# A change to a kernel

A Trainium2 kernel in Tile for eight cores. Each change is traced through the code before it is run; then its result is given, and at the end why.

## The inputs

From the reference program:

~~~python
D_MODEL = 1024
BATCH = 1
SEQ = 512
DEPTH = 2
CTX_LEN = 256
GRID_W = 64
SGU_HEADS = 4
SGU_HEAD_DIM = 64
SGU_W = SGU_HEADS * SGU_HEAD_DIM
CHUNK = 128
FNET_GROUPS = 4
FNET_GROUP_DIM = 64
FNET_W = FNET_GROUPS * FNET_GROUP_DIM
MLA_HEADS = 4
QK_NOPE_DIM = 128
QK_ROPE_DIM = 64
QK_DIM = QK_NOPE_DIM + QK_ROPE_DIM
V_DIM = 128
Q_LORA = 256
KV_LORA = 128
MLA_W = MLA_HEADS * V_DIM
Q_BLOCK = 128
ROPE_THETA = 10000.0
OFF_U = 0
OFF_V = OFF_U + SGU_W
OFF_F = OFF_V + SGU_W
OFF_Q = OFF_F + FNET_W
OFF_KV = OFF_Q + Q_LORA
OFF_KR = OFF_KV + KV_LORA
IN_W = OFF_KR + QK_ROPE_DIM
MIX_W = SGU_W + FNET_W + MLA_W
N_EXPERTS = 16
EC_FACTOR = 2
D_EXPERT = 512
EPS = 1e-6
kernel_name = "hybrid_dit_sgu_fnet_mla_ecmoe"
_drawn_inputs = setup_float32
def setup_float32(seed: int = 0) -> dict:
    key = jax.random.key(0)
    ks = jax.random.split(key, 22)
    def nrm(k, shape, scale):
        return jax.random.normal(k, shape, jnp.float32) * scale
    return {
        "x": nrm(ks[0], (BATCH, SEQ, D_MODEL), 1.0),
        "c": nrm(ks[1], (BATCH, D_MODEL), 1.0),
        "ctx": nrm(ks[2], (BATCH, CTX_LEN, D_MODEL), 1.0),
        "c_ctx": nrm(ks[3], (D_MODEL,), 1.0),
        "w_ada": nrm(ks[4], (DEPTH, D_MODEL, 6 * D_MODEL), 0.5 * D_MODEL ** -0.5),
        "b_ada": nrm(ks[5], (DEPTH, 6 * D_MODEL), 0.01),
        "w_in": nrm(ks[6], (DEPTH, D_MODEL, IN_W), D_MODEL ** -0.5),
        "sgu_norm": 1.0 + nrm(ks[7], (DEPTH, SGU_W), 0.01),
        "w_sgu": nrm(ks[8], (DEPTH, SGU_HEADS, CHUNK, CHUNK), CHUNK ** -0.5),
        "b_sgu": 1.0 + nrm(ks[9], (DEPTH, SGU_HEADS, CHUNK), 0.01),
        "q_lora_norm": 1.0 + nrm(ks[10], (DEPTH, Q_LORA), 0.01),
        "w_uq": nrm(ks[11], (DEPTH, Q_LORA, MLA_HEADS * QK_DIM), Q_LORA ** -0.5),
        "kv_lora_norm": 1.0 + nrm(ks[12], (DEPTH, KV_LORA), 0.01),
        "w_ukv": nrm(ks[13], (DEPTH, KV_LORA, MLA_HEADS * (QK_NOPE_DIM + V_DIM)), KV_LORA ** -0.5),
        "q_norm": 1.0 + nrm(ks[14], (DEPTH, QK_DIM), 0.01),
        "k_norm": 1.0 + nrm(ks[15], (DEPTH, QK_DIM), 0.01),
        "w_out": nrm(ks[16], (DEPTH, MIX_W, D_MODEL), MIX_W ** -0.5),
        "w_router": nrm(ks[17], (DEPTH, D_MODEL, N_EXPERTS), D_MODEL ** -0.5),
        "w_gate": nrm(ks[18], (DEPTH, N_EXPERTS, D_MODEL, D_EXPERT), D_MODEL ** -0.5),
        "w_up": nrm(ks[19], (DEPTH, N_EXPERTS, D_MODEL, D_EXPERT), D_MODEL ** -0.5),
        "w_down": nrm(ks[20], (DEPTH, N_EXPERTS, D_EXPERT, D_MODEL), D_EXPERT ** -0.5),
    }
def setup_float32(seed=0):
    import zlib
    import numpy as np
    out = dict(_drawn_inputs(seed))
    spreads = {}
    factors = {'ctx': 4.679,
     'b_ada': 4.495,
     'sgu_norm': 8.0,
     'b_sgu': 8.0,
     'q_lora_norm': 8.0,
     'kv_lora_norm': 8.0,
     'q_norm': 8.0,
     'k_norm': 8.0}
    for name, (base, spread) in spreads.items():
        noise = np.random.default_rng([zlib.crc32(name.encode()), seed]).standard_normal(out[name].shape)
        drawn = base * np.exp(spread * noise) if base else spread * noise
        out[name] = __import__('jax').numpy.asarray(drawn.astype(out[name].dtype))
    for name, factor in factors.items():
        out[name] = (out[name] * factor).astype(out[name].dtype)
    return out
def setup_inputs():
    return {k: jnp.asarray(v).astype(jnp.bfloat16) for k, v in setup_float32(0).items()}
~~~

## The kernel

This version passes the check below. Parts that the changes do not touch are left out, as marked.

~~~python
import numpy as np
import concourse.bass as bass
from concourse import mybir
F32, F16, BF, I32 = mybir.dt.float32, mybir.dt.float16, mybir.dt.bfloat16, mybir.dt.int32
ACT = mybir.ActivationFunctionType
ALU = mybir.AluOpType
AX = mybir.AxisListType
GROUPS = [list(range(8))]
CORES = ("core_a", "core_b", "hbm")
GC = 0.7978845608028654
def input_shard_spec():
    return {
# ... lines 13 to 20 left out
def _tables():
# ... lines 22 to 28 left out
    c5, s5 = dft(512, 512 ** -0.5)
# ... lines 30 to 59 left out
    for r in range(8):
        for g in range(2):
            for b in range(2):
                pos = np.full(64, r) if b == 0 else np.arange(64)
                for s in range(2):
                    rows = slice(g * 64 + b * 32 + s * 16, g * 64 + b * 32 + s * 16 + 16)
# ... lines 66 to 71 left out
def kernel(tc, ins, outs):
    nc = tc.nc
    V, S, G, PE = nc.vector, nc.scalar, nc.gpsimd, nc.tensor
# ... lines 75 to 80 left out
    with es:
        cst = es.enter_context(tc.sbuf_pool(name="cst", bufs=1))
# ... lines 83 to 85 left out
        w2 = es.enter_context(tc.sbuf_pool(name="w2", bufs=2))
        sm = es.enter_context(tc.sbuf_pool(name="sm", bufs=4))
        ps = es.enter_context(tc.psum_pool(name="ps", bufs=8))
        es.enter_context(tc.manual_schedule(engines={mybir.EngineType.PE, mybir.EngineType.SP, mybir.EngineType.Pool}))
        def bank(dt=F32):
            n = 512 if dt == F32 else 1024
            return ps.tile([128, n], dt, name="bank", tag="bank")
# ... lines 93 to 113 left out
        crow = cst.tile([16, 128], BF, name="crow")
        load(crow[0:8, :], ins["c"][0, :].rearrange("(t p) -> t p", p=128))
        load(crow[8:16, :], ins["c_ctx"][:].rearrange("(t p) -> t p", p=128))
        id32 = cst.tile([128, 128], F32, name="id32")
# ... lines 118 to 123 left out
        def load_u(l, gate=None):
            d = L[l]
            d["wukv"] = wp.tile([128, 4, 256], BF, name="wukv", tag="wukv")
            if gate is not None:
                G.tensor_copy(d["wukv"][0:1, 0, 0:1], gate)
# ... lines 129 to 131 left out
        def load_in(l, part, gate=None):
# ... lines 133 to 137 left out
            if gate is not None:
                G.tensor_copy(w[0:1, 0, 0:1], gate)
# ... lines 140 to 147 left out
        def load_n(l):
            d = L[l]
            d["sgn"] = st.tile([96, 256], BF, name=f"sgn{l}")
            load(d["sgn"][:], ins["sgu_norm"][l].partition_broadcast(96))
# ... lines 152 to 156 left out
        def load_out(l, half, gate=None):
            d = L[l]
            w = wp.tile([128, 4, 1024], BF, name="wout", tag=f"wout{half}")
            d[f"wout{half}"] = w
            if gate is not None:
                G.tensor_copy(w[0:1, 0, 0:1], gate)
            load(w[:], ins["w_out"][l].rearrange("(t p) f -> p t f", p=128)[:, half * 4:half * 4 + 4, :])
        def load_r(l):
            d = L[l]
            d["wr"] = st.tile([128, 8, 16], BF, name=f"wr{l}")
            load(d["wr"][:], ins["w_router"][l].rearrange("(t p) e -> p t e", p=128))
        def load_moe(l, e, which, gate=None):
            d = L[l]
            for w in which:
                nm, src = {"g": ("wg", ins["w_gate"]), "u": ("wu", ins["w_up"]), "d": ("wd", ins["w_down"])}[w]
                a = mp.tile([128, 4, 1024] if w == "d" else [128, 8, 512], BF, name=nm, tag=nm)
                if gate is not None:
                    G.tensor_copy(a[0:1, 0, 0:1], gate)
                    gate = None
                load(a[:], src[l, e].rearrange("(t p) f -> p t f", p=128))
                d[nm + str(e)] = a
# ... lines 178 to 180 left out
        vrow = cst.tile([10, 128], BF, name="vrow")
# ... lines 182 to 185 left out
        rrow = cst.tile([4, 64], BF, name="rrow")
        load(rrow[0:2, :], ins["q_norm"][:, 128:192])
        load(rrow[2:4, :], ins["k_norm"][:, 128:192])
        rope = cst.tile([128, 192], F32, name="rope")
        load(rope[:], tabs["rope"][bass.ds(pid, 1), :, :].rearrange("o p f -> (o p) f"))
        mhalf = cst.tile([128, 4], F32, name="mhalf")
        G.memset(mhalf[:], -0.5)
        ones = cst.tile([128, 1], BF, name="ones")
# ... lines 194 to 202 stand in the diff
            V.memset(oneh[:, h, h:h + 1], 1.0)
        qrz = [cst.tile([128, 2, 2, 128], F16, name=f"qrz{i}") for i in range(2)]
        for q in qrz:
            G.memset(q[:], 0.0)
        def stage_s(l):
            d = L[l]
            d["wst"] = st.tile([64, 4, 4, 128], BF, name="wst", tag="part1" if l == 0 else "rx4")
            G.memset(d["wst"][:], 0.0)
            if l == 0:
                d["wsct"] = st.tile([32, 4, 2, 128], BF, name="wsct", tag="vC")
                G.memset(d["wsct"][:], 0.0)
        stage_s(0)
        def gelu2(x, shape, tag):
            a = w2.tile(shape, F32, name="g_a", tag=tag + "a", bufs=1)
            S.activation(a[:], x, ACT.Square, scale=(0.044715 * GC) ** 0.5)
            V.scalar_tensor_tensor(a[:], a[:], GC, x, ALU.add, ALU.mult)
            S.activation(a[:], a[:], ACT.Tanh)
            V.scalar_tensor_tensor(a[:], a[:], 1.0, x, ALU.add, ALU.mult)
            return a
        def warm(n):
            b = bank()
            for _ in range(n):
                PE.matmul(b[:].rearrange("p (a f) -> p a f", a=4), id16[:], id16[:].unsqueeze(1).to_broadcast([128, 4, 128]), start=True, stop=True)
        def conds(nt):
            return [(0, 0, 64)] + ([(1, 64, 96)] if nt == 96 else [])
        def row_bcast(b, nt, eps):
            r = sm.tile([128, 1], F32, name="rcol", tag="rcol")
# ... lines 230 to 232 left out
            rsq = sm.tile([128, 1], F32, name="rsq", tag="rsq")
            G.tensor_tensor(rsq[0:nt, :], r[0:nt, :], r[0:nt, :], ALU.mult)
            rbs = w2.tile([128, 96], F32, name="rb", tag="rb")
            S.copy(rbs[:, 0:nt], b2[:, 0:nt])
# ... lines 237 to 245 left out
        def normalize(xv, rb, nt):
            t_ = w2.tile([128, 8, 96], F32, name="xn", tag="xn", bufs=1)
            for hb in range(2):
                V.tensor_tensor(t_[:, hb * 4:hb * 4 + 4, 0:nt], xv[hb], rb[0][:, 0:nt].unsqueeze(1).to_broadcast([128, 4, nt]), ALU.mult)
            return t_
        def modulate(xv, rb, mod, part, nt, lo, xn=None):
            t_ = xn
            if xn is None:
                t_ = w2.tile([128, 8, 96], F32, name="xn", tag="xn", bufs=1)
                for hb in range(2):
                    for t, c0, c1 in conds(nt):
                        sc = mod[:, (part + 1) * 8 + hb * 4:(part + 1) * 8 + hb * 4 + 4, t:t + 1].to_broadcast([128, 4, c1 - c0])
                        V.tensor_tensor(t_[:, hb * 4:hb * 4 + 4, c0:c1], xv[hb][:, :, c0:c1], sc, ALU.mult)
            hh = w2.tile([128, 8, 96], F16, name="hh", tag="hh", bufs=1)
            hl = w2.tile([128, 8, 96], F16, name="hl", tag="hl", bufs=1) if lo else None
            chunks = ((V, 0, 3), (G, 6, 8), (V, 3, 6))
            rb, rbs = rb[0], rb[1]
            for eng, a, z in chunks:
                h = t_[:, a:z, 0:nt]
                if xn is None:
                    eng.tensor_tensor(h, h, (rb if eng is V else rbs)[:, 0:nt].unsqueeze(1).to_broadcast([128, z - a, nt]), ALU.mult)
                else:
                    for t, c0, c1 in conds(nt):
                        sc = mod[:, (part + 1) * 8 + a:(part + 1) * 8 + z, t:t + 1].to_broadcast([128, z - a, c1 - c0])
                        eng.tensor_tensor(t_[:, a:z, c0:c1], t_[:, a:z, c0:c1], sc, ALU.mult)
                for t, c0, c1 in conds(nt):
                    sh = mod[:, part * 8 + a:part * 8 + z, t:t + 1].to_broadcast([128, z - a, c1 - c0])
                    o = t_ if lo else hh
                    eng.tensor_tensor(o[:, a:z, c0:c1], t_[:, a:z, c0:c1], sh, ALU.add)
                if lo:
                    S.copy(hh[:, a:z, 0:nt], h)
# ... lines 277 to 280 left out
        id_bf = cst.tile([128, 128], BF, name="id_bf")
        V.tensor_copy(id_bf[:], id32[:])
        id16 = cst.tile([128, 128], F16, name="id16")
        V.tensor_copy(id16[:], id32[:])
        csil = w2.tile([16, 128], F32, name="csil", tag="sqn64", bufs=1)
        S.activation(csil[:], crow[:], ACT.Tanh, scale=0.5)
        V.scalar_tensor_tensor(csil[:], csil[:], 1.0, crow[:], ALU.add, ALU.mult)
        cb = bank()
        PE.transpose(cb[:, 0:16], csil[:], id32[0:16, 0:16])
        chl = cst.tile([128, 8, 2, 2], F16, name="chl")
# ... lines 291 to 293 left out
        def ada_mine(l):
            bb = bank()
            brf = w2.tile([6, 128], F32, name="brf", tag="gu64a", bufs=1)
            S.copy(brf[:], brow[l][:])
            PE.transpose(bb[:, 0:6], brf[:], id32[0:6, 0:6])
            bcol = sm.tile([128, 6], F32, name="bcol", tag="bcol")
            S.copy(bcol[:], bb[:, 0:6])
# ... lines 301 to 307 left out
            V.tensor_tensor(mine[:], pv[:, :, 0, :], bcol[:].unsqueeze(2).to_broadcast([128, 6, 2]), ALU.add)
            V.tensor_tensor(mine[:], mine[:], pv[:, :, 1, :], ALU.add)
            return mine
        def ada_recv(cc, sem, mod, mine):
            inc = cc.remote_dma_broadcast_einops(mod[:].rearrange("p (r i) t -> p r (i t)", r=8), mine[:].rearrange("p i t -> p (i t)"),
                                                 remote_sem=sem, repeat="R p f -> S p R f")
            cc.wait_inc(sem, inc, acquire=[mod[:]])
        def ada_fix(mod):
            for part in (1, 4):
                V.tensor_scalar(mod[:, part * 8:part * 8 + 8, :], mod[:, part * 8:part * 8 + 8, :], 1.0, None, ALU.add)
# ... lines 318 to 328 left out
        with tc.collective(replica_groups=GROUPS, shared_outs=[mod[:]], sems=1) as cc:
            ada_recv(cc, cc.sems[0], mod, mine0)
# ... lines 331 to 333 left out
        sel = cst.tile([4, 384], F16, name="sel")
        load(sel[:], tabs["sel"][:, :])
        ind = cst.tile([4, 256], F16, name="ind")
        load(ind[:], tabs["ind"][:, :])
        dft = cst.tile([128, 640], F16, name="dft")
        load(dft[:], tabs["dft"][bass.ds(pid, 1), :, :].rearrange("o p f -> (o p) f"))
        fblk = cst.tile([128, 256], F16, name="fblk")
        load(fblk[:], tabs["fblk"][:, :])
# ... lines 342 to 347 stand in the diff
        S.copy(rrf[:, 0, :].rearrange("p (g f) -> p g f", g=2), rrow[:].unsqueeze(1).to_broadcast([4, 2, 64]))
        for g in range(2):
            dv = rrf[:, 1, g * 64:(g + 1) * 64].rearrange("p (b s i) -> p b s i", b=2, s=2)
            sv = rrow[:].rearrange("p (b s i) -> p b s i", b=2, s=2)
            for s in range(2):
                S.copy(dv[:, :, s, :], sv[:, :, 1 - s, :])
# ... lines 354 to 357 left out
        vcol = cst.tile([128, 20], F32, name="vcol")
        S.copy(vcol[:, 0:18], b[:, 0:18])
# ... lines 360 to 374 left out
        def prep_qr(l, eng):
            d = L[l]
            wqr = d["wqr"] = wp.tile([128, 2, 2, 256], BF, name="wqr", tag="wqr")
            for kt in range(2):
                qs = d["wuq"][:, kt, :, 128:192]
                eng.tensor_copy(wqr[:, kt, 0, :].rearrange("p (h f) -> p h f", h=4), qs)
                dv = wqr[:, kt, 1, :].rearrange("p (h b s i) -> p h b s i", h=4, b=2, s=2)
                sv = qs.rearrange("p h (b s i) -> p h b s i", b=2, s=2)
                for s in range(2):
                    eng.tensor_copy(dv[:, :, :, s, :], sv[:, :, :, 1 - s, :])
        def prep_u(l):
# ... lines 386 to 390 left out
            S.copy(wukT[:].rearrange("p h f -> p (h f)"), b[:, 0:512])
# ... lines 392 to 397 left out
        def prep_s(l):
# ... lines 399 to 401 left out
            for h in range(4):
                S.copy(wst[:, h, :, bass.ds((pids // 2) * 32, 32)], wv[:, h])
# ... lines 404 to 409 left out
            S.copy(wsT[:].rearrange("p h j f -> p (h j f)"), b[:])
            if l == 0:
                wsct = d["wsct"]
                wv = d["wsc"][:].rearrange("p h (q j) -> p h j q", j=2)
                for h in range(4):
                    S.copy(wsct[:, h, :, bass.ds((pids // 4) * 64, 64)], wv[:, h])
# ... lines 416 to 421 left out
                S.copy(wcT[:].rearrange("p h j f -> p (h j f)"), b[:, 0:256])
        def ag_rows(cc, sem, dst, src, p0, p1, j):
            inc = cc.remote_dma_broadcast_einops(dst[:], src[p0:p1, :].rearrange_multi_partition("(p j) f -> p j f", j=j),
                                                 remote_sem=sem, repeat="R p j f -> S (R p) j f")
            cc.wait_inc(sem, inc, acquire=[dst[:]])
        for l in range(2):
            last = l == 1
            d = L[l]
            TQ = 64 if last else 96
# ... lines 431 to 435 left out
            if l == 0:
                prep_qr(0, G)
# ... lines 438 to 440 left out
            tokk = st.tile([96, 128], F16, name="tokk", tag="tokk")
            rkm = st.tile([4, 2, 96], F16, name="rkm", tag="rkm")
            tokv = st.tile([96, 512], F16, name="tokv", tag="tokv")
# ... lines 444 to 447 left out
            vX = st.tile([128, 4, 512], F16, name="vX", tag="rx4")
            vC = st.tile([128, 2, 512], F16, name="vC", tag="vC")
            win1 = d["win1"]
            bvf, bu = bank(), bank()
            sets = [(0, 64)] + ([] if last else [(64, 32)])
            QA, QR, RQ = [], qrz, []
            cc_ = tc.collective(replica_groups=GROUPS, shared_outs=[aT[:], aK[:], kX[:], kC[:], vX[:]] + ([] if last else [vC[:]]), sems=6)
            cc = cc_.__enter__()
            s0, s1, s2, s3, s4, s5 = cc.sems
# ... lines 457 to 459 left out
            def proj(o, w, n):
                for i, hx in enumerate((hh, hl)):
                    for dt in range(8):
                        PE.matmul(o, w(dt), hx[:, dt, 0:n], start=dt == 0 and i == 0, stop=dt == 7 and i == 1)
# ... lines 464 to 470 stand in the diff
            proj(bkr[0][:, 0:96], lambda dt: d["wkr"][:, dt, 0:128], 96)
            bms = bank()
            PE.matmul(bms[0:96, 0:1], sqk[:], onesk[:], start=True, stop=True)
# ... lines 474 to 480 stand in the diff
            bks = bank()
            PE.transpose(bks[:, 0:96], bc(rkc0[:], [96, 128]), id32[0:96, 0:96])
            msgT = st.tile([128, 4, 96], F16, name="msgT", tag="msgT")
            ck = w2.tile([128, 96], F32, name="ck", tag="ck", bufs=1)
            V.tensor_tensor(kr[:, 1, :], bkr[1][:, 0:96], rt[:, 3, :], ALU.mult)
            V.tensor_tensor(ck[:], ckp[:], bks[:, 0:96], ALU.mult)
            V.tensor_tensor(kr[:, 0, :], kr[:, 0, :], kr[:, 1, :], ALU.add)
            V.tensor_copy(msgT[:, 0, :], ck[:])
            S.copy(msgT[:, 2, :], kr[:, 0, :])
# ... lines 490 to 492 left out
            i0 = cc.remote_dma_broadcast_einops(aT[:], msgT[:].rearrange("p a n -> p (a n)"), remote_sem=s0, repeat="R p f -> S p R f")
            cc.wait_inc(s0, i0, acquire=[aT[:]])
            qh = w2.tile([128, 2, 96], F16, name="qh", tag="qh", bufs=1)
            ql = w2.tile([128, 2, 96], F16, name="ql", tag="ql", bufs=1)
            sqp = w2.tile([128, 2, 96], BF, name="sqp", tag="sqp", bufs=1)
            def q_split(kt):
                col = vcol[:, l * 2 + kt:l * 2 + kt + 1]
                S.activation(qh[:, kt, 0:TQ], bq[kt][:, 0:TQ], ACT.Copy, scale=col)
                V.scalar_tensor_tensor(ql[:, kt, 0:TQ], bq[kt][:, 0:TQ], col, qh[:, kt, 0:TQ], ALU.mult, ALU.subtract)
            bkn = bank()
            for h in range(4):
                PE.matmul(bkn[:, h * 96:(h + 1) * 96], d["wukv"][:, h, 0:128], msgT[:, 0, :], start=True, stop=True)
            btk = bank(F16)
# ... lines 506 to 519 stand in the diff
            PE.matmul(brk[0:96, 0:4], sqr_[0:64, :], oneh[0:64, 4, :], start=False, stop=True)
            rkc = sm.tile([96, 4], F32, name="rkc", tag="rkc", bufs=1)
            S.copy(rkc[:], brk[0:96, 0:4])
            pw(rkc[:], rkc[:], 1e-6, False)
            bqn, bqr = bank(), bank()
            for h in range(4):
                k = 0
                for qx in (qh, ql):
                    for kt in range(2):
                        PE.matmul(bqn[:, h * 96:h * 96 + TQ], d["wuq"][:, kt, h, 0:128], qx[:, kt, 0:TQ], start=k == 0, stop=k == 3)
                        k += 1
            for o in range(2):
                for hp in range(2):
                    k = 0
                    for qx in (qh, ql):
                        for kt in range(2):
                            c0 = (o * 2 + hp) * 96
                            PE.matmul(bqr[:, c0:c0 + TQ], d["wqr"][:, kt, o, hp * 128:(hp + 1) * 128], qx[:, kt, 0:TQ], start=k == 0, stop=k == 3)
# ... lines 538 to 549 left out
            V.tensor_tensor(ra[:, :, 0:TQ], qrv[:, 0, :, :], rt[:, 0, 0:TQ].unsqueeze(1).to_broadcast([128, 2, TQ]), ALU.mult)
            V.tensor_tensor(rb_[:, :, 0:TQ], qrv[:, 1, :, :], rt[:, 1, 0:TQ].unsqueeze(1).to_broadcast([128, 2, TQ]), ALU.mult)
            V.tensor_tensor(ra[:, :, 0:TQ], ra[:, :, 0:TQ], rb_[:, :, 0:TQ], ALU.add)
            V.tensor_copy(rkm[:, 0, :], brf_[0:4, 0:96])
            V.tensor_tensor(rkm[:, 1, :], brf_[0:4, 0:96], rkm[:, 0, :], ALU.subtract)
            for kt in range(2):
                S.activation(sqp[:, kt, 0:TQ], bq[kt][:, 0:TQ], ACT.Square, scale=(192e-6 / 256) ** 0.5)
# ... lines 557 to 563 stand in the diff
            vf(range(0, 4))
            bqa = bank()
            for h in range(4):
                PE.matmul(bqa[:, h * 96:h * 96 + TQ], d["wukT"][:, h, :], nh[:, h, 0:TQ], start=True, stop=False)
                PE.matmul(bqa[:, h * 96:h * 96 + TQ], d["wukT"][:, h, :], nl[:, h, 0:TQ], start=False, stop=True)
            vf(range(4, 8))
            qav = bqa[:, 0:384].rearrange("p (h n) -> p h n", h=4)
            def q_final(si):
                c0, n = sets[si]
                qa = w2.tile([128, 2, 4, n], F16, name="qa", tag=f"qa{n}", bufs=1)
                S.copy(qa[:, 0, :, :], qav[:, :, c0:c0 + n])
                qr = qrz[si]
                parts = []
                for g in range(2):
                    rows = slice(g * 64, g * 64 + 64)
                    for hs in ((slice(0, 2),) if n == 64 else (slice(0, 1), slice(1, 2))):
                        cc0 = g * 64 if n == 64 else (2 * hs.start + g) * 32
                        parts.append((rows, hs, cc0))
                for rows, hs, cc0 in parts:
                    G.tensor_copy(qr[rows, hs, 0, cc0:cc0 + n], ra[rows, hs, c0:c0 + n])
                V.tensor_tensor(qa[:, 1, :, :], qav[:, :, c0:c0 + n], qa[:, 0, :, :], ALU.subtract)
                for rows, hs, cc0 in parts:
                    V.tensor_tensor(qr[rows, hs, 1, cc0:cc0 + n], ra[rows, hs, c0:c0 + n], qr[rows, hs, 0, cc0:cc0 + n], ALU.subtract)
                QA.append(qa)
            sqr = w2.tile([128, 2, 96], BF, name="sqr", tag="sqr", bufs=1)
            S.activation(sqr[:, :, 0:TQ], qrv[:, 0, :, :], ACT.Square)
            sqns = []
            for c0, n in sets:
                sqns.append(w2.tile([128, 4, n], BF, name="sqn", tag=f"sqn{n}", bufs=1))
# ... lines 593 to 597 left out
            def gelu_a(x, shape, tag):
                a = w2.tile(shape, F32, name="g_a", tag=tag + "a", bufs=1)
                S.activation(a[:], x, ACT.Square, scale=(0.044715 * GC) ** 0.5)
                V.scalar_tensor_tensor(a[:], a[:], GC, x, ALU.add, ALU.mult)
                S.activation(a[:], a[:], ACT.Tanh)
                return a
            def gelu_b(a, x):
                V.scalar_tensor_tensor(a[:], a[:], 1.0, x, ALU.add, ALU.mult)
            gvx, gux = bvf[0:TQ, 0:256], bu[:, 0:192].rearrange("p (f n) -> p f n", f=2)[:, :, 0:TQ]
            g2 = gelu_a(gvx, [TQ, 256], "gv")
            if not last:
                S.activation(sqns[1][:], qnv[:, :, 64:96], ACT.Square)
                q_final(1)
            gelu_b(g2, gvx)
            ssv = sm.tile([96, 2], F32, name="ssv", tag="ssv")
            junk = w2.tile([128, 512], BF, name="junk", tag="junk", bufs=1)
            S.activation(junk[0:TQ, 0:256], g2[:], ACT.Square, scale=1.0 / 16, accum_out=ssv[0:TQ, 0:1])
            S.copy(tokv[0:TQ, 256:512], bvf[0:TQ, 256:512])
            G.tensor_scalar(ssv[0:TQ, 1:2], ssv[0:TQ, 0:1], 4e-6, 4.0, ALU.add, ALU.mult)
            G.tensor_tensor(ssv[0:TQ, 1:2], ssv[0:TQ, 1:2], mhalf[0:TQ, 0:1], ALU.pow)
# ... lines 618 to 620 left out
            PT = [st.tile([128, 6, 256], F16, name="PTx", tag="PTx")]
            if not last:
                PT.append(st.tile([128, 2, 128], F16, name="PTc", tag="PTc"))
            class Job:
                pass
            def job(si, hp):
                J = Job()
                J.si, J.hp = si, hp
                J.blocks = [(0, 64, 0), (64, 32, 512)] if si == 0 else [(64, 32, 0)]
                J.W = 768 if si == 0 else 256
                return J
            def j_scores(J):
                hs = slice(2 * J.hp, 2 * J.hp + 2) if J.si == 0 else slice(0, 4)
                qa, qr = QA[J.si], QR[J.si]
                J.bk = []
                for c0, n, o in J.blocks:
                    bk = bank()
                    terms = [(qa[:, a, hs, :].rearrange("p h n -> p (h n)"), kTv[:, b, :, c0:c0 + n]) for a, b in ((0, 0), (1, 0), (0, 1))]
                    for p_ in ((J.hp,) if J.si == 0 else (0, 1)):
                        terms += [(qr[:, p_, a, :], kTv[:, 2 + b, :, c0:c0 + n]) for a, b in ((0, 0), (1, 0), (0, 1))]
                    for k, (a, b) in enumerate(terms):
                        PE.matmul(bk[:, 0:8 * n].rearrange("p (r n) -> p r n", r=8), a, b, start=k == 0, stop=k == len(terms) - 1)
                    J.bk.append(bk)
            def j_sel(J):
                sl = sel[:, J.hp * 128:(J.hp + 1) * 128] if J.si == 0 else sel[:, 256:384]
                J.rkb = []
                for c0, n, o in J.blocks:
                    brr = bank()
                    for a in range(2):
                        PE.matmul(brr[:, 0:8 * n].rearrange("p (r n) -> p r n", r=8), sl, rkv4[:, a, :, c0:c0 + n], start=a == 0, stop=a == 1)
                    rkb = w2.tile([128, 512], F32, name="rkb", tag="rkb", bufs=2)
                    S.copy(rkb[:, 0:8 * n], brr[:, 0:8 * n])
                    J.rkb.append(rkb)
            def j_max(J):
                J.sc = w2.tile([128, J.W], F32, name="sc", tag="sc768")
                J.mx = sm.tile([128, 3], F32, name="mx", tag="mx")
                for bi, (c0, n, o) in enumerate(J.blocks):
                    V.tensor_tensor_reduce(J.sc[:, o:o + 8 * n], J.bk[bi][:, 0:8 * n], J.rkb[bi][:, 0:8 * n], 1.0,
                                           -3e38 if bi == 0 else J.mx[:, 0:1], ALU.mult, ALU.max, J.mx[:, bi:bi + 1])
            def q_sums(si):
                c0, n = sets[si]
                sqn = sqns[si]
# ... lines 663 to 683 stand in the diff
            def j_exp(J):
                J.rqs = RQ[J.si][:, J.hp:J.hp + 1] if J.si == 0 else RQ[J.si][:, 0:1]
                V.scalar_tensor_tensor(J.mx[:, 2:3], J.mx[:, len(J.blocks) - 1:len(J.blocks)], -1.0, J.rqs, ALU.mult, ALU.mult)
                J.pr = w2.tile([128, J.W], F16, name="pr", tag=f"pr{J.W}")
                J.rs = sm.tile([128, 1], F32, name="rsum", tag="rsum")
                S.activation(J.pr[:], J.sc[:], ACT.Exp, bias=J.mx[:, 2:3], scale=J.rqs, accum_out=J.rs[:])
            def j_diag(J):
                ri = sm.tile([128, 1], F32, name="rinv", tag="rinv")
                V.reciprocal(ri[:], J.rs[:])
                J.dg = w2.tile([128, 128], F16, name="dg", tag="dg", bufs=3)
                V.tensor_scalar(J.dg[:], id16[:], ri[:], None, ALU.mult)
            def j_trans(J):
                tl = []
                if J.si == 0:
                    xj = J.pr[:, 0:512].rearrange("p (q j) -> p j q", j=4)
                    tl += [xj[:, j, :] for j in range(4)]
                    cv_ = J.pr[:, 512:768].rearrange("p (q j) -> p j q", j=2)
                else:
                    cv_ = J.pr[:, 0:256].rearrange("p (q j) -> p j q", j=2)
                tl += [cv_[:, j, :] for j in range(2)]
                bts = [bank(), bank()] if J.si == 0 else [bank()]
                for k, a in enumerate(tl):
                    PE.matmul(bts[k // 4][:, (k % 4) * 128:(k % 4 + 1) * 128], a, J.dg[:], start=True, stop=True)
                for i, b_ in enumerate(bts):
                    nk = min(4, len(tl) - 4 * i)
                    dst = PT[J.si][:, 4 * i:4 * i + nk, J.hp * 128:(J.hp + 1) * 128] if J.si == 0 else PT[J.si][:]
                    (S.copy if i == 0 else V.tensor_copy)(dst, b_[:, 0:nk * 128].rearrange("p (k n) -> p k n", k=nk))
# ... lines 711 to 738 stand in the diff
                    A, nj, wt = (vX, 4, d["wsT"]) if si == 0 else (vC, 2, d.get("wcT"))
                    for g in range(2):
                        h = ft * 2 + g
# ... lines 742 to 748 stand in the diff
            def fft1(ft):
                bf_ = bank()
                for j in range(4):
                    PE.matmul(bf_[:, 0:128], vX[:, j, 256 + ft * 128:384 + ft * 128], dft[:, j * 128:(j + 1) * 128], start=j == 0, stop=j == 3)
                if not last:
                    for j in range(2):
                        PE.matmul(bf_[:, 128:192], vC[:, j, 256 + ft * 128:384 + ft * 128], dft[:, 512 + j * 64:576 + j * 64], start=j == 0, stop=j == 1)
                fa = w2.tile([128, 192], F16, name="fa", tag="fa")
                S.copy(fa[:, 0:2 * TQ], bf_[:, 0:2 * TQ])
                bff.append(fa)
            def fft2(ft):
                bf2 = bank()
                for c0, n, o in [(0, 64, 0)] + ([] if last else [(64, 32, 128)]):
                    for a in range(2):
                        PE.matmul(bf2[:, c0:c0 + n], fblk[:, a * 128:(a + 1) * 128], bff[ft][:, o + a * n:o + a * n + n], start=a == 0, stop=a == 1)
                V.tensor_copy(mix[:, 2 + ft, 0:TQ], bf2[:, 0:TQ])
            j_max(J0)
            j_sel(J1)
            j_exp(J0)
            j_max(J1)
            j_exp(J1)
            j_diag(J0)
            if not last:
                Jc = jobs_[2]
                j_scores(Jc)
# ... lines 774 to 813 stand in the diff
            bo2 = [bank(), bank()]
            def out_mm(half, hb):
                w = d[f"wout{half}"]
                if half == 0:
                    PE.matmul(bo2[hb][:, 0:4 * TQ], id16[:], zero[:, 0:4 * TQ], start=True, stop=False)
# ... lines 819 to 824 left out
            def pv(si):
                c0, n = sets[si]
                bo = bank()
                keys = ([kX[:, j, :] for j in range(4)] if si == 0 else []) + [kC[:, j, :] for j in range(2)]
                N = 4 * n
                for k, kk in enumerate(keys):
                    PE.matmul(bo[:, 0:N], kk, PT[si][:, k, :], start=k == 0, stop=k == len(keys) - 1)
                ol = w2.tile([128, N], F16, name="ol", tag=f"ol{N}", bufs=1)
                V.tensor_copy(ol[:], bo[:, 0:N])
                ols.append(ol)
            def uv(si):
                c0, n = sets[si]
                N = 4 * n
                bv = bank()
                for h in range(4):
                    PE.matmul(bv[:, h * n:(h + 1) * n], d["wukv"][:, h, 128:256], ols[si][:, h * n:(h + 1) * n], start=True, stop=True)
                S.copy(mix[:, 4:8, c0:c0 + n], bv[:, 0:N].rearrange("p (h n) -> p h n", h=4))
            pv(0)
            if not last:
# ... lines 844 to 846 left out
            if not last:
# ... lines 848 to 853 left out
            souts = [gX[:], hX[:]] + ([] if last else [gC[:], hC[:]])
            cc_ = tc.collective(replica_groups=GROUPS, shared_outs=souts, sems=4)
            cc = cc_.__enter__()
            tmp = w2.tile([128, 8, 96], F32, name="tmp", tag="xn", bufs=1)
            sq = w2.tile([128, 8, 96], BF, name="sq", tag="sqb", bufs=1)
            for hb in range(2):
                out_mm(1, hb)
                hv = slice(hb * 4, hb * 4 + 4)
                ov = bo2[hb][:, 0:4 * TQ].rearrange("p (d n) -> p d n", d=4)
                for t, c0, c1 in conds(TQ):
# ... lines 864 to 872 stand in the diff
                V.tensor_tensor(xm[:, hv, 0:TQ], x1[:, hv, 0:TQ], scr[:, hv, 0:TQ], ALU.mult)
            b = bank()
            order = [4, 5, 6, 7, 0, 1, 2, 3]
            for dt in order:
                PE.matmul(b[0:TQ, 0:1], sq[:, dt, 0:TQ], onesd[:], start=dt == 4, stop=dt == 3)
            rr = sm.tile([128, 1], F32, name="rr", tag="rr")
            V.tensor_scalar(rr[0:TQ, :], b[0:TQ, 0:1], 1e-6, rb[2][0:TQ, :], ALU.add, ALU.mult)
            G.tensor_tensor(rr[0:TQ, :], rr[0:TQ, :], mhalf[0:TQ, 0:1], ALU.pow)
            bl = bank()
            for dt in order:
                PE.matmul(bl[0:TQ, 0:16], xm[:, dt, 0:TQ], d["wr"][:, dt, :], start=dt == 4, stop=dt == 3)
            bh = bank(F16)
            for dt in range(8):
                PE.transpose(bh[0:TQ, dt * 128:(dt + 1) * 128], xm[:, dt, 0:TQ], id16[:])
            lg = sm.tile([96, 16], F32, name="lg", tag="lg", bufs=1)
            V.scalar_tensor_tensor(lg[0:TQ, :], bl[0:TQ, 0:16], rr[0:TQ, :], shw[0:TQ, :], ALU.mult, ALU.add)
            nm = sm.tile([96, 1], F32, name="rnm", tag="rnm")
            V.tensor_reduce(nm[0:TQ, :], lg[0:TQ, :], axis=AX.X, op=ALU.max, negate=True)
            aff = st.tile([96, 16], F32, name="aff", tag="aff")
            asum = sm.tile([96, 1], F32, name="asum", tag="asum")
            S.activation(aff[0:TQ, :], lg[0:TQ, :], ACT.Exp, bias=nm[0:TQ, :], accum_out=asum[0:TQ, :])
            hs_ = st.tile([96, 1024], F16, name="hs", tag="hs")
            V.scalar_tensor_tensor(hs_[0:TQ, 0:512], bh[0:TQ, 0:512], rr[0:TQ, :], shr[0:TQ, 0:512], ALU.mult, ALU.add)
            V.reciprocal(asum[0:TQ, :], asum[0:TQ, :])
            V.tensor_scalar(aff[0:TQ, :], aff[0:TQ, :], asum[0:TQ, :], None, ALU.mult)
            V.scalar_tensor_tensor(hs_[0:TQ, 512:1024], bh[0:TQ, 512:1024], rr[0:TQ, :], shr[0:TQ, 512:1024], ALU.mult, ALU.add)
            ms.__exit__(None, None, None)
            s0, s1, s2, s3 = cc.sems
            for sem, dst, src, p0, p1, j in [(s0, gX, aff, 0, 64, 4), (s1, gC, aff, 64, 96, 2), (s2, hX, hs_, 0, 64, 4), (s3, hC, hs_, 64, 96, 2)]:
                if not (last and p0 == 64):
                    ag_rows(cc, sem, dst, src, p0, p1, j)
            cc_.__exit__(None, None, None)
# ... lines 905 to 912 left out
            jobs = [(gX, 4, 64, "x")] + ([] if last else [(gC, 2, 32, "c")])
            Ssel, Sgt, Sg = [], [], []
            rk_ = []
            for gt, nj, cap, nmx in jobs:
# ... lines 917 to 920 left out
                rows = []
                for e in (1, 0):
                    br = bank()
                    for j in range(nj):
                        PE.transpose(br[:, j * 128:(j + 1) * 128], own[:, j, e:e + 1].to_broadcast([128, 128]), id32[:])
                    rows.append(br)
                rk_.append((own, oneg, rows))
            warm(8)
            for (gt, nj, cap, nmx), (own, oneg, rows) in zip(jobs, rk_):
                N = nj * 128
                rank = st.tile([128, 2, nj], F32, name="rank" + nmx, tag="rank" + nmx)
                s_ = st.tile([128, nj, 2, cap], F16, name="ssel" + nmx, tag="tokv" if nmx == "x" else "sselc")
                for j in range(nj):
                    jk = w2.tile([128, 512], BF, name="jk", tag="junk", bufs=1)
                    S.activation(jk[:, 0:N], rows[0][:, 0:N], ACT.Sign, bias=oneg[:, j, 1:2], accum_out=rank[:, 1, j:j + 1])
                for j in range(nj):
                    jk = w2.tile([128, 512], BF, name="jk2", tag="sqb", bufs=1)
                    V.tensor_scalar(jk[:, 0:N], rows[1][:, 0:N], own[:, j, 0:1], None, ALU.is_gt, ALU.add, accum_out=rank[:, 0, j:j + 1])
                V.tensor_scalar(rank[:, 1, :], rank[:, 1, :], N - 1.0, 0.5, ALU.add, ALU.mult)
                for e in (0, 1):
                    V.tensor_tensor(s_[:, :, e, :], iota[:, 0:cap].unsqueeze(1).to_broadcast([128, nj, cap]),
                                    rank[:, e, :].unsqueeze(2).to_broadcast([128, nj, cap]), ALU.is_equal)
                sg = st.tile([128, nj, 2, cap], F16, name="sg" + nmx, tag="mix" if nmx == "x" else "sgc")
                oh = st.tile([128, nj, 2], F32, name="oh" + nmx, tag="oh" + nmx)
                G.tensor_scalar(oh[:], own[:], 0.5, None, ALU.mult)
                G.tensor_tensor(sg[:].rearrange("p j e c -> p (j e) c"), s_[:].rearrange("p j e c -> p (j e) c"),
                                oh[:].rearrange("p j e -> p (j e)").unsqueeze(2).to_broadcast([128, nj * 2, cap]), ALU.mult)
                Ssel.append(s_), Sg.append(sg)
            E = 64 if last else 96
# ... lines 950 to 1007 left out
            cc = tc.collective(replica_groups=GROUPS, shared_outs=[r[:] for r in rec] + ([] if last else [mod1[:]]), sems=2 if last else 3)
# ... lines 1009 to 1060 left out
        cc = tc.collective(replica_groups=GROUPS, shared_outs=[f[:] for f in fin], sems=2)
# ... lines 1062 to 1075 left out
~~~

## The check

Each version is built for the chip and then run in the instruction-level simulator with its race detector on. The run must end, and the outputs must be finite and agree with the reference within bounds. A version can fail by a data race, a semaphore race, a deadlock, NaN or inf, wrong values, a read of memory that it has not written, or a refusal by the build. The simulator fills memory that was never written with NaN and refuses most reads of bytes that still belong to an earlier tile. Tile gives a tile its slot at its first write; tiles of one tag take their slots in the order in which the code first writes them, while other ready work may be reordered; a deadlock over slots is found when the kernel is built.

## Change 1, to the kernel above

~~~diff
--- before.py
+++ after.py
@@ -194,9 +194,9 @@
         V.memset(ones[:], 1.0)
         onesd = cst.tile([128, 1], BF, name="onesd")
         V.memset(onesd[:], 1.0 / 1024)
-        onesk = cst.tile([128, 1], F32, name="onesk")
+        onesk = cst.tile([128, 1], BF, name="onesk")
         V.memset(onesk[:], 1.0 / 128)
-        oneh = cst.tile([128, 5, 4], F32, name="oneh")
+        oneh = cst.tile([128, 5, 4], BF, name="oneh")
         V.memset(oneh[:], 0.0)
         V.memset(oneh[:, 4, :], 1.0)
         for h in range(4):
@@ -342,6 +342,7 @@
         iota = cst.tile([128, 64], F32, name="iota")
         load(iota[:], tabs["iota"][:, :])
         load_r(0)
+        load_out(0, 0)
         vrf = w2.tile([10, 128], F32, name="vrf", tag="ol256", bufs=1)
         S.copy(vrf[:], vrow[:])
         rrf = w2.tile([4, 2, 128], F32, name="rrf", tag="junk", bufs=1)
@@ -464,7 +465,7 @@
             def proj_q(kt):
                 proj(bq[kt][:, 0:TQ], lambda dt: win0[:, dt, kt * 128:128 + kt * 128], TQ)
             proj(bkv[:, 0:96], lambda dt: win0[:, dt, 256:384], 96)
-            sqk = w2.tile([128, 96], F32, name="sqk", tag="sqk", bufs=1)
+            sqk = w2.tile([128, 96], BF, name="sqk", tag="sqk", bufs=1)
             S.activation(sqk[:], bkv[:, 0:96], ACT.Square)
             ckp = w2.tile([128, 96], F32, name="ckp", tag="ckp", bufs=1)
             S.activation(ckp[:], bkv[:, 0:96], ACT.Copy, scale=vcol[:, 8 + l:9 + l])
@@ -474,7 +475,7 @@
             rkc0 = sm.tile([96, 1], F32, name="rkc0", tag="rkc0")
             pw(rkc0[:], bms[0:96, 0:1], 1e-6)
             kr = w2.tile([128, 2, 96], F32, name="kr", tag="kr", bufs=1)
-            sqr_ = w2.tile([128, 96], F32, name="sqkr", tag="sqkr", bufs=1)
+            sqr_ = w2.tile([128, 96], BF, name="sqkr", tag="sqkr", bufs=1)
             V.tensor_tensor(kr[:, 0, :], bkr[0][:, 0:96], rt[:, 2, :], ALU.mult)
             S.activation(sqr_[:], bkr[0][:, 0:96], ACT.Square, scale=192 ** -0.5)
             proj(bkr[1][:, 0:96], lambda dt: d["wkr"][:, dt, 128:256], 96)
@@ -506,14 +507,14 @@
             PE.transpose(btk[0:96, 0:128], msgT[:, 0, :], id16[:])
             proj_q(1)
             q_split(0)
-            sqn_ = w2.tile([128, 4, 96], F32, name="sqkn", tag="sqkn", bufs=1)
+            sqn_ = w2.tile([128, 4, 96], BF, name="sqkn", tag="sqkn", bufs=1)
             S.activation(sqn_[:].rearrange("p h n -> p (h n)"), bkn[:, 0:384], ACT.Square, scale=192 ** -0.5)
             V.tensor_copy(tokk[:], btk[0:96, 0:128])
             q_split(1)
             ag_rows(cc, s1, kX, tokk, 0, 64, 4)
             ag_rows(cc, s2, kC, tokk, 64, 96, 2)
             if l == 0:
-                load_out(0, 0, tokk[0:1, 0:1])
+                load_out(0, 1, tokk[0:1, 0:1])
             brk = bank()
             for h in range(4):
                 PE.matmul(brk[0:96, 0:4], sqn_[:, h, :], oneh[:, h, :], start=h == 0, stop=False)
@@ -557,7 +558,14 @@
             i3 = cc.remote_dma_broadcast_einops(aK[:], rkm[:].rearrange("p a n -> p (a n)"), remote_sem=s3, repeat="R p f -> S p R f")
             cc.wait_inc(s3, i3, acquire=[aK[:]])
             if l == 0:
-                load_out(0, 1, rkm[0:1, 0, 0:1])
+                load_moe(0, 0, "g", rkm[0:1, 0, 0:1])
+            sqpe = []
+            for c0, n in sets:
+                hpb = 2 if n == 64 else 4
+                e_ = w2.tile([128, 2, hpb, n], BF, name="sqpe", tag=f"sqpe{n}", bufs=1)
+                for kt in range(2):
+                    G.tensor_copy(e_[:, kt], sqp[:, kt, c0:c0 + n].unsqueeze(1).to_broadcast([128, hpb, n]))
+                sqpe.append(e_)
             def vf(dts):
                 for dt in dts:
                     PE.matmul(bvf[0:TQ, :], hh[:, dt, 0:TQ], win1[:, dt, 256:768], start=dt == 0, stop=dt == 7)
@@ -663,21 +671,19 @@
                 nb = 2 if n == 64 else 1
                 hpb = 4 // nb
                 bq_ = bank()
-                brq, brh = bq_[:, 0:2], bq_[:, 2:4]
                 for b_ in range(nb):
-                    PE.matmul(brq[:, b_:b_ + 1], sqn[:, b_ * hpb:(b_ + 1) * hpb, :].rearrange("p h n -> p (h n)"), ones[:], start=True, stop=True)
+                    o = bq_[:, b_:b_ + 1]
+                    PE.matmul(o, sqn[:, b_ * hpb:(b_ + 1) * hpb, :].rearrange("p h n -> p (h n)"), ones[:], start=True, stop=False)
+                    for kt in range(2):
+                        PE.matmul(o, sqpe[si][:, kt].rearrange("p h n -> p (h n)"), ones[:], start=False, stop=False)
                     for hq in range(hpb):
                         h = b_ * hpb + hq
                         rows = slice((h % 2) * 64, (h % 2) * 64 + 64)
-                        o = brh[hq * n:(hq + 1) * n, b_:b_ + 1]
-                        for kt in range(2):
-                            PE.matmul(o, sqp[:, kt, c0:c0 + n], ones[:], start=kt == 0, stop=False)
-                        PE.matmul(o, sqr[rows, h // 2, c0:c0 + n], ones[rows, :], start=False, stop=True)
-                return nb, brq, brh
-            def q_scale(si, nb, brq, brh):
+                        PE.matmul(bq_[hq * n:(hq + 1) * n, b_:b_ + 1], sqr[rows, h // 2, c0:c0 + n], ones[rows, :], start=False, stop=hq == hpb - 1)
+                return nb, bq_
+            def q_scale(si, nb, bq_):
                 v1 = sm.tile([128, 2], F32, name="v1", tag=f"v1{nb}")
-                V.tensor_scalar(v1[:, 0:nb], brq[:, 0:nb], 192e-12, None, ALU.add)
-                V.tensor_tensor(v1[:, 0:nb], v1[:, 0:nb], brh[:, 0:nb], ALU.add)
+                V.tensor_scalar(v1[:, 0:nb], bq_[:, 0:nb], 192e-12, None, ALU.add)
                 rq = sm.tile([128, 2], F32, name="rq", tag=f"rq{nb}")
                 G.tensor_tensor(rq[:, 0:nb], v1[:, 0:nb], mhalf[:, 0:nb], ALU.pow)
                 RQ.append(rq)
@@ -711,28 +717,36 @@
             jobs_ = [job(0, 0), job(0, 1)] + ([] if last else [job(1, None)])
             J0, J1 = jobs_[0], jobs_[1]
             j_scores(J0)
+            V.scalar_tensor_tensor(tokv[0:TQ, 0:256], g2[:], ssv[0:TQ, 1:2], d["sgn"][0:TQ, :], ALU.mult, ALU.mult)
+            ag_rows(cc, s4, vX, tokv, 0, 64, 4)
+            if not last:
+                ag_rows(cc, s5, vC, tokv, 64, 96, 2)
+            cc_.__exit__(None, None, None)
+            if l == 0:
+                load_moe(0, 0, "ud", tokv[0:1, 0:1])
+                load_moe(0, 1, "gud")
+                load_r(1)
+            else:
+                load_moe(1, 0, "ud", tokv[0:1, 0:1])
+                load_moe(1, 1, "gud")
+            u2 = gelu_a(gux, [128, 2, TQ], f"gu{TQ}")
+            gelu_b(u2, gux)
+            j_sel(J0)
             j_scores(J1)
+            qs = q_sums(0)
+            j_max(J0)
+            q_scale(0, *qs)
+            j_sel(J1)
+            j_exp(J0)
+            j_max(J1)
+            j_exp(J1)
+            j_diag(J0)
             b = bank()
             nt = 96 if l == 0 else 64
             for ft in range(2):
                 PE.matmul(b[:, ft * 96:ft * 96 + nt], ind[:, ft * 128:(ft + 1) * 128], d["bs"][:, 0:nt], start=True, stop=True)
             bsT = d["bsT"] = st.tile([128, 2, 96], F32, name="bsT", tag="bsT")
             S.copy(bsT[:, :, 0:nt], b[:, 0:192].rearrange("p (f n) -> p f n", f=2)[:, :, 0:nt])
-            V.scalar_tensor_tensor(tokv[0:TQ, 0:256], g2[:], ssv[0:TQ, 1:2], d["sgn"][0:TQ, :], ALU.mult, ALU.mult)
-            ag_rows(cc, s4, vX, tokv, 0, 64, 4)
-            if not last:
-                ag_rows(cc, s5, vC, tokv, 64, 96, 2)
-            cc_.__exit__(None, None, None)
-            j_sel(J0)
-            qs = q_sums(0)
-            q_scale(0, *qs)
-            if l == 0:
-                load_moe(0, 0, "gud", tokv[0:1, 0:1])
-                load_moe(0, 1, "gud")
-                load_r(1)
-            else:
-                load_moe(1, 0, "ud", tokv[0:1, 0:1])
-                load_moe(1, 1, "gud")
             def sgu(ft):
                 bz = bank()
                 for si, (c0, n) in enumerate(sets):
@@ -742,7 +756,7 @@
                         for j in range(nj):
                             PE.matmul(bz[g * 64:g * 64 + 64, c0:c0 + n], A[:, j, h * 64:64 + h * 64], wt[:, h, j, :],
                                       start=j == 0, stop=j == nj - 1)
-                zt = w2.tile([128, 96], F32, name="zt", tag="sqk", bufs=1)
+                zt = w2.tile([128, 96], F32, name="zt", tag="zt", bufs=1)
                 V.tensor_tensor(zt[:, 0:TQ], bz[:, 0:TQ], d["bsT"][:, ft, 0:TQ], ALU.add)
                 V.tensor_tensor(mix[:, ft, 0:TQ], zt[:, 0:TQ], u2[:, ft, :], ALU.mult)
             bff = []
@@ -774,40 +788,33 @@
                 j_sel(Jc)
                 qs = q_sums(1)
                 q_scale(1, *qs)
+            if not last:
+                Jc = jobs_[2]
+                j_scores(Jc)
+                j_sel(Jc)
+                qs = q_sums(1)
+                q_scale(1, *qs)
             fft1(0)
             j_trans(J0)
-            j_diag(J1)
             if not last:
                 j_max(Jc)
                 j_exp(Jc)
+            j_diag(J1)
             fft1(1)
             j_trans(J1)
-            u2 = gelu_a(gux, [128, 2, TQ], f"gu{TQ}")
-            gelu_b(u2, gux)
+            if not last:
+                j_diag(Jc)
+                j_trans(Jc)
+            sgu(0)
+            sgu(1)
+            fft2(0)
+            fft2(1)
             sh16 = sm.tile([128, 8, 2], F16, name="sh16", tag="sh16", bufs=1)
             G.tensor_copy(sh16[:], mod[:, 24:32, :])
             scr = w2.tile([128, 8, 96], F32, name="scr", tag="sc768")
             for t, c0, c1 in conds(TQ):
                 G.tensor_tensor(scr[:, :, c0:c1], mod[:, 32:40, t:t + 1].to_broadcast([128, 8, c1 - c0]),
                                 rb[1][:, c0:c1].unsqueeze(1).to_broadcast([128, 8, c1 - c0]), ALU.mult)
-            bsr, bsw = bank(F16), bank()
-            shr = w2.tile([96, 1024], F16, name="shr", tag="rkb")
-            shw = sm.tile([96, 16], F32, name="shw", tag="shw", bufs=1)
-            for t, c0, c1 in conds(TQ):
-                for dt in range(8):
-                    shb = sh16[:, dt, t:t + 1].to_broadcast([128, c1 - c0])
-                    PE.transpose(bsr[c0:c1, dt * 128:(dt + 1) * 128], shb, id16[:])
-                for dt in range(8):
-                    PE.matmul(bsw[c0:c1, 0:16], sh16[:, dt, t:t + 1].to_broadcast([128, c1 - c0]), d["wr"][:, dt, :], start=dt == 0, stop=dt == 7)
-            if not last:
-                j_diag(Jc)
-                j_trans(Jc)
-            S.copy(shr[0:TQ, :], bsr[0:TQ, :])
-            S.copy(shw[0:TQ, :], bsw[0:TQ, 0:16])
-            sgu(0)
-            sgu(1)
-            fft2(0)
-            fft2(1)
             x1 = st.tile([128, 8, 96], F32, name="xT", tag="xT", bufs=2)
             zero = st.tile([128, 384], F16, name="zero", tag="tokv")
             G.memset(zero[:], 0.0)
@@ -864,9 +871,21 @@
                     g = mod[:, 16 + hb * 4:20 + hb * 4, t:t + 1].to_broadcast([128, 4, c1 - c0])
                     V.tensor_tensor(tmp[:, hv, c0:c1], ov[:, :, c0:c1], g, ALU.mult)
                 (G if hb == 0 else V).tensor_tensor(x1[:, hv, 0:TQ], tmp[:, hv, 0:TQ], xT[:, hv, 0:TQ], ALU.add)
+            bsr, bsw = bank(F16), bank()
+            shr = w2.tile([96, 1024], F16, name="shr", tag="rkb")
+            shw = sm.tile([96, 16], F32, name="shw", tag="shw", bufs=1)
+            for t, c0, c1 in conds(TQ):
+                for dt in range(8):
+                    shb = sh16[:, dt, t:t + 1].to_broadcast([128, c1 - c0])
+                    PE.matmul(bsw[c0:c1, 0:16], shb, d["wr"][:, dt, :], start=dt == 0, stop=dt == 7)
+                for dt in range(8):
+                    shb = sh16[:, dt, t:t + 1].to_broadcast([128, c1 - c0])
+                    PE.transpose(bsr[c0:c1, dt * 128:(dt + 1) * 128], shb, id16[:])
+            S.copy(shw[0:TQ, :], bsw[0:TQ, 0:16])
             for hb in (1, 0):
                 hv = slice(hb * 4, hb * 4 + 4)
                 S.activation(sq[:, hv, 0:TQ], x1[:, hv, 0:TQ], ACT.Square)
+            S.copy(shr[0:TQ, :], bsr[0:TQ, :])
             xm = w2.tile([128, 8, 96], F16, name="xm", tag="hh", bufs=1)
             for hb in (1, 0):
                 hv = slice(hb * 4, hb * 4 + 4)
~~~

### Trace

1. Hunks in the diff's order.
 - `onesk` and `oneh` become BF constants.
 - `load_out(0, 0)` moves early and loses its gate.
 - `sqk`, `sqr_` and `sqn_` become BF.
 - `load_out(0, 1, ...)` is gated by `tokk`, and `load_moe(0, 0, "g", ...)` by `rkm`.
 - New `sqpe` tiles (tags `sqpe64`, `sqpe32`) are written by `G`.
 - `q_sums` accumulates everything into `bq_[:, b_:b_+1]`, and `q_scale` loses one add.
 - After `j_scores(J0)`, the `tokv` send, the loads, `u2`, `j_sel(J0)`, `j_scores(J1)`, `q_sums(0)`, `j_max(J0)`, `q_scale`, `j_sel(J1)`, `j_exp(J0)`, `j_max(J1)`, `j_exp(J1)` and `j_diag(J0)` come early.
 - `zt` gets its own tag.
 - A second `Jc` block is added; `u2` and the `bsr`/`bsw` work leave; `sgu` and `fft2` are reordered.
 - `bsr`, `bsw`, `shr` and `shw` are filled after `x1`.

2. BF operands. `PE.matmul(bms[0:96, 0:1], sqk[:], onesk[:], ...)` now has BF on both sides. `brk` pairs `sqn_` and `sqr_` with `oneh`, all BF. Outputs are F32 banks. 1/128 and 1 are exact in BF; rounding of the squares averages over many terms. This closes.

3. Loads. `load_out(0, 0)` writes tag `wout0` without a gate, and `load_out(0, 1, tokk[0:1, 0:1])` writes tag `wout1` after `tokk` is written by `V.tensor_copy(tokk[:], ...)`. `load_moe(0, 0, "g", rkm[0:1, 0, 0:1])` registers `wg0`; the later `"ud"` call registers `wu0` and `wd0`. For l=0 every name is present once. For l=1 the `"g"` load was already outside the printed call, and the changed lines leave it so.

4. `sqpe`. `e_` is [128, 2, hpb, n] BF in SBUF, with `G` reading `sqp`, also SBUF, which is legal since no PSUM is involved. `sqp` is written by the `S.activation(sqp[...], ACT.Square...)` loop just before. The slices are 0:64 and 64:96, and TQ covers them. For si=0, hpb*n = 2*64 = 128 columns; for si=1, 4*32 = 128. This closes.

5. `q_sums` accumulation. For b_=0, the first matmul has start=True on 128 partitions of column 0; two `sqpe` matmuls add; then two `sqr` matmuls add on partitions 0:64 and 64:128. For b_=1, start=True clears the bank's bits. Does that spoil column 0? As the Trainium skill's PSUM page says, bits are cleared and data stays, and column 0 is already finished. For n=32, the row groups 0, 32, 64 and 96 are whole quadrants. This closes.

6. What follows the early calls? Between the hunk at old line 742 and the one at old line 774 the offset is 14 at both ends, so the old lines between are unchanged. They contain, after `fft2`:
 `j_max(J0)`, `j_sel(J1)`, `j_exp(J0)`, `j_max(J1)`, `j_exp(J1)`, `j_diag(J0)`, then `if not last:` with `Jc`.
 So these calls now run twice, as does the `Jc` block that the next hunk adds after its copy. Values alone would repeat harmlessly: `RQ` gains an extra entry at index 2, and index 1 is still a right one.

7. Question: do the slots survive the repetition? `rkb` is allocated in `j_sel` by `w2.tile([128, 512], F32, name="rkb", tag="rkb", bufs=2)`. Job 0 has two blocks, `[(0, 64, 0), (64, 32, 512)]`, so each `j_sel` takes two tiles. Trip list for l=0:
 - `j_sel(J0)`: r1, r2 fill both slots.
 - first `j_max(J0)`: writes sc tile c1 and reads r1, r2.
 - first `j_sel(J1)`: r3, r4, first written by `S.copy(rkb[:, 0:8 * n], ...)`; each needs a slot of r1 or r2 freed.
 - first `j_max(J1)`: writes c2 and reads r3, r4.
 - second `j_max(J0)`: no `j_sel(J0)` precedes it, so `J.rkb` is still [r1, r2]; it writes c3 and reads r1, r2.
 A tile is released only once all its accessors are done, so r1 and r2 stay held until the second `j_max(J0)`.

8. Can the second `j_max(J0)` be moved ahead of r3's first write? `V` is not among the engines (PE, SP, Pool) of the first `manual_schedule`; suppose that its ready work may be reordered. Its output is `J.sc = w2.tile([128, J.W], F32, name="sc", tag="sc768")`, the third first-write of tag `sc768`. Tiles of one tag are first written in code order, so c3 follows c2. c2 is first written by the first `j_max(J1)`:
 `V.tensor_tensor_reduce(J.sc[:, o:o + 8 * n], J.bk[bi]..., J.rkb[bi]...)`,
 whose bi=0 trip reads r3. `mx`, taken from `sm`, gives the same order.
 The cycle: r3's copy waits for r1's or r2's release; that waits for the second `j_max(J0)`; that waits for c3, which comes after c2; c2 waits for r3. No other line frees an `rkb` slot.

9. Could only one slot be needed? c2's first write reads r3 alone, so one freed slot would do. r1 is last read by the bi=0 trip of the second `j_max(J0)`, which itself writes c3. r2 is last read by the bi=1 trip, after c3. Neither frees without c3, so the cycle holds.

10. PSUM adds pressure the same way: J0's two score banks are held until the second `j_max(J0)`, J1's two until the second `j_max(J1)`, while PE in program order asks for more of eight. The full count needs unprinted lines, and step 8 does not depend on it.

11. Remaining places. `zt` with its own tag and `[128, 96]` F32 adds little. `bsr`/`bsw` are written by PE after `sh16`, and `shw` and `shr` are copied before `lg` and `hs_` read them. `shr` uses tag `rkb` after every `rkb` tile in code order. `u2` is made before `sgu` reads it.

12. Forecast: arithmetic, operands and loads hold up. The leftover first sequence rereads `J0.rkb` after `j_sel(J1)` has asked for the same two slots, and tag order on `sc768` bars the reread from going first. That circular wait occurs on every schedule and should surface while the kernel is being built, ahead of any numeric check.

Verdict before the run: it deadlocks (chance of passing: 5 in 100).

### Result

The version deadlocked.

~~~text
concourse.bass_interp.DeadlockException: Deadlock detected!
Tile rkb_800 (needed by I-801, InstTensorCopy from kernel.py::660) is waiting for a slot of tag 'rkb' (without tag= or offset=, a tile's tag is its name) of pool 'w2' (bufs=2); all of that tag's slots are held by rkb_757, rkb_762.
Tile bank_837 (needed by I-838, InstMatmult from kernel.py::658) is waiting for a slot of tag 'bank' (without tag= or offset=, a tile's tag is its name) of pool 'ps' (bufs=8); all of that tag's slots are held by bank_717, bank_724, bank_764, bank_771, bank_797, bank_802, bank_823, bank_832.
If the tiles on a line above must be live at the same time, raise bufs= for their tag or give some of them another tag.
Core 0, ins I-806, InstTensorCopy from kernel.py::660 deadlocked waiting for instruction I-801, InstTensorCopy from kernel.py::660 to start in instruction I-806
Core 0, ins I-810, InstActivation from kernel.py::695 deadlocked waiting for instruction I-806, InstTensorCopy from kernel.py::660 to start in instruction I-810
Core 0, ins I-813, InstCustomDveAnt from kernel.py::666 deadlocked waiting for instruction I-801, InstTensorCopy from kernel.py::660 to complete in instruction I-813
Core 0, ins I-814, InstCustomDveAnt from kernel.py::666 deadlocked waiting for instruction I-813, InstCustomDveAnt from kernel.py::666 to complete in instruction I-814
Core 0, ins I-814, InstCustomDveAnt from kernel.py::666 deadlocked waiting for instruction I-806, InstTensorCopy from kernel.py::660 to complete in instruction I-814
Core 0, ins I-815, InstTensorScalarPtr from kernel.py::692 deadlocked waiting for instruction I-814, InstCustomDveAnt from kernel.py::666 to complete in instruction I-815
Core 0, ins I-818, InstActivation from kernel.py::695 deadlocked waiting for instruction I-814, InstCustomDveAnt from kernel.py::666 to complete in instruction I-818
[cut]
~~~

## Trying a fix

Steps 6 to 9 found this. `rkb_757` and `rkb_762` are step 7's r1 and r2; `rkb_800`, needed by I-801, is r3. I-813 waiting for I-801 is the first `j_max(J1)`. `bank_837` is step 10's pressure. The repair drops both repetitions of step 6.

~~~diff
--- before.py
+++ after.py
@@ -777,16 +777,4 @@
                         PE.matmul(bf2[:, c0:c0 + n], fblk[:, a * 128:(a + 1) * 128], bff[ft][:, o + a * n:o + a * n + n], start=a == 0, stop=a == 1)
                 V.tensor_copy(mix[:, 2 + ft, 0:TQ], bf2[:, 0:TQ])
-            j_max(J0)
-            j_sel(J1)
-            j_exp(J0)
-            j_max(J1)
-            j_exp(J1)
-            j_diag(J0)
-            if not last:
-                Jc = jobs_[2]
-                j_scores(Jc)
-                j_sel(Jc)
-                qs = q_sums(1)
-                q_scale(1, *qs)
             if not last:
                 Jc = jobs_[2]
~~~

Each job is now scored, scaled and exponentiated once. `j_max(J0)` is the last reader of its two `rkb` tiles and needs nothing from `j_sel(J1)`, so both slots and the score banks free in order. The third `sc768` tile, for `Jc`, waits only for `j_exp(J0)`. No tile is added. Remaining risks are the merged accumulation in `q_sums`, whose first columns end without a stop on every quadrant, and BF rounding of the squares; both look tolerable. Chance of passing: 85 in 100.

The patched version stopped with an error in the simulator.

~~~text
concourse.bass_interp.WorkerFailure: Worker process crashed during simulation: 5 (exit code 1), 8 (exit code 1)
Worker 5 raised RuntimeError: I-784: start=True matmul into bank_778 clears the has_written bits of its PSUM bank on partitions 0-127 while an accumulation group is still open there (no stop=True yet): that group's next start=False matmul would overwrite its partial sums instead of accumulating
(The other workers' errors are in this exception's `raised`, and on stderr.)
~~~

### A second try, on top of the first

The run shows the deadlock gone: the first cause was right, and the build now reaches a fault that it hid. I-784 is a start=True matmul into `bank_778` with a group open there. Counted from I-779, `q_sums(0)` issues for `b_` = 0 one `sqn`, two `sqpe` and two `sqr` matmuls, I-779 to I-783; I-784 is then the `sqn` start for `b_` = 1. The change's `stop=hq == hpb - 1` puts the only stop on partitions 64:128, so 0:64 stays open, contrary to step 5's "already finished". `q_sums(1)` has the same slip: only 96:128 gets a stop. One repair is a stop on all 128 partitions of each column. Issuing the full-height `sqpe` matmuls last, the second with the stop, supplies it without an added matmul.

~~~diff
--- before.py
+++ after.py
@@ -675,10 +675,10 @@
                     o = bq_[:, b_:b_ + 1]
                     PE.matmul(o, sqn[:, b_ * hpb:(b_ + 1) * hpb, :].rearrange("p h n -> p (h n)"), ones[:], start=True, stop=False)
-                    for kt in range(2):
-                        PE.matmul(o, sqpe[si][:, kt].rearrange("p h n -> p (h n)"), ones[:], start=False, stop=False)
                     for hq in range(hpb):
                         h = b_ * hpb + hq
                         rows = slice((h % 2) * 64, (h % 2) * 64 + 64)
-                        PE.matmul(bq_[hq * n:(hq + 1) * n, b_:b_ + 1], sqr[rows, h // 2, c0:c0 + n], ones[rows, :], start=False, stop=hq == hpb - 1)
+                        PE.matmul(bq_[hq * n:(hq + 1) * n, b_:b_ + 1], sqr[rows, h // 2, c0:c0 + n], ones[rows, :], start=False, stop=False)
+                    for kt in range(2):
+                        PE.matmul(o, sqpe[si][:, kt].rearrange("p h n -> p (h n)"), ones[:], start=False, stop=kt == 1)
                 return nb, bq_
             def q_scale(si, nb, bq_):
~~~

Each column now opens and closes with a matmul over all 128 partitions, and the `sqr` parts add between them, so the start for `b_` = 1 finds nothing open, and a later tile in that bank finds none either. The terms are the same, added in another order, and the matmul count stays. What remains is the accuracy of the BF squares and a fault that the stopped simulation had not yet reached, such as one in the moved `bsr` and `bsw` work. Chance of passing: 85 in 100.

The patched version passed the check.

The run confirms both repairs together: one pass over each job, and every column of `bq_` closed on 128 partitions. The first patch removes the deadlock. The second only quiets the check: it sums the same terms in another order and moves the stop, and on a chip no sum was at risk. Neither gives up a part of the change that matters to it, and neither was run on a chip. In the second cause "the build now reaches" is wrong: the error came from the simulator. "Contrary to step 5's 'already finished'" is wrong too: step 5 spoke of the data of column 0, which was finished; only the checker's group was open. The early loads and the moved `bsr` and `bsw` work passed along with it, untested alone.

## Why change 1 failed

Tiles of one tag are first written in code order, the check's rule for slots, and a slot is free only once all accessors of its tile are done. Before the change, the block after `fft2` was the only sequence, so `j_max(J0)` freed both `rkb` slots before `j_sel(J1)` needed them.

The second fault has a rule of its own. The simulator counts a group as open until a matmul with stop=True has covered its partitions, and refuses a start=True matmul into a bank and partitions where one is open, since start clears the bits of the whole bank. As the Trainium skill's page "PSUM — Partial Sum Buffer" has it, the stop flag has no observable effect on the hardware and clearing the bits leaves the data. Column 0 had received all its terms before the start for column 1, so its sum stood, and this second objection is the checker's alone. Before the change each `brh` slice ended with its own stop=True before the next start.

On a chip. The build stops while the instructions are being ordered, so no program exists and nothing reaches a chip.

The trace in hindsight. Steps 7 and 8 decided the deadlock: J0's two `rkb` tiles were kept alive by the second `j_max(J0)`, itself placed after the first `j_max(J1)` by the order of `sc768`, while that first `j_max(J1)` reads a tile that needs one of their slots. Step 6's equal offsets of 14 rightly showed that the old block survived between hunks. Step 10 left the bank count open because of unprinted lines; the message settles that all eight were held. Step 5 asked whether the second start spoils column 0 and answered for the data, where it holds; it did not ask which partitions the stops cover, and the simulator refused that once the deadlock was gone. Its "This closes" was therefore false for the check. The patched version keeps the BF operands and the `sqpe` sum, with its matmuls reordered, and agrees with the reference within the bounds.

To carry over. When a diff inserts a sequence earlier, check in the unchanged lines between its hunks whether the old sequence remains. For each repeated read of a tile, ask whether its slot is needed by a tile that must be first written before that read. When several matmuls are merged into one accumulation group, check that the stops cover every partition that the start opened, before the next start that touches those partitions of the bank. The simulator asks for this even where all the terms have already been added.
